# A change to a kernel

A Trainium2 kernel in raw Bass. Each change is traced through the code before it is run; then its result is given, and at the end why.

## The inputs

From the reference program:

~~~python
D_MODEL = 1024
BATCH = 1
SEQ = 256
DEPTH = 2
N_MIXERS = 2
N_A = (DEPTH + N_MIXERS - 1) // N_MIXERS
N_B = DEPTH // N_MIXERS
RWKV_HEAD = 64
RWKV_HEADS = D_MODEL // RWKV_HEAD
D_DECAY_LORA = max(32, int(round(1.8 * D_MODEL ** 0.5 / 32)) * 32)
D_AAA_LORA = max(32, int(round(1.8 * D_MODEL ** 0.5 / 32)) * 32)
D_MV_LORA = max(32, int(round(1.3 * D_MODEL ** 0.5 / 32)) * 32)
D_GATE_LORA = max(32, int(round(0.6 * D_MODEL ** 0.8 / 32)) * 32)
GN_EPS = RWKV_HEAD * 1e-5
ATT_HEADS = 16
ATT_HEAD_DIM = D_MODEL // ATT_HEADS
KV_LATENT = 128
IDX_HEADS = 8
IDX_DIM = 64
TOPK_MAX = 256
TOPK_DIV = 4
Q_BLOCK = 128
DSA_PROJ = ATT_HEADS * ATT_HEAD_DIM + KV_LATENT + IDX_HEADS * IDX_DIM + IDX_DIM + IDX_HEADS
REL_BUCKETS = 32
REL_MAX_DIST = 128
FFN_HIDDEN = -(-8 * D_MODEL // (3 * 256)) * 256
DEEPNORM_ALPHA = (2 * DEPTH) ** 0.25
DEEPNORM_BETA = (8 * DEPTH) ** -0.25
LN_EPS = 1e-5
DEPTH_2 = 4
N_MIXERS_2 = 3
N_FOX_LAYERS = (DEPTH_2 + 2) // 3
def setup_inputs(seed=0):
    out = dict(first_inputs(seed))
    for name, value in second_inputs(seed + 1).items():
        if name != "x":
            out[name + "_2"] = value
    return out
def setup_inputs(seed=0):
    import zlib
    import numpy as np
    out = dict(_drawn_inputs(seed))
    spreads = {}
    factors = {'rwkv_w1': 5.678,
     'rwkv_w2': 6.048,
     'rwkv_a1': 2.706,
     'rwkv_a2': 2.688,
     'rwkv_k_k': 5.525,
     'rwkv_k_a': 3.451,
     'rwkv_lnx_g': 4.338,
     'rwkv_lnx_b': 4.184,
     'dsa_kv_norm': 6.44,
     'fox_q_gain_2': 8.0,
     'fox_k_gain_2': 8.0,
     'gla_o_gain_2': 4.555,
     'gdn_o_gain_2': 5.702}
    for name, (base, spread) in spreads.items():
        noise = np.random.default_rng([zlib.crc32(name.encode()), seed]).standard_normal(out[name].shape)
        drawn = base * np.exp(spread * noise) if base else spread * noise
        out[name] = jnp.asarray(drawn.astype(out[name].dtype))
    for name, factor in factors.items():
        out[name] = (out[name] * factor).astype(out[name].dtype)
    return out
~~~

## The kernel

This version passes the check below. Parts that the changes do not touch are left out, as marked.

~~~python
from contextlib import ExitStack, contextmanager
import numpy as np
import concourse.bass as bass
from concourse import mybir
F32 = mybir.dt.float32
F32R = mybir.dt.float32r
U32 = mybir.dt.uint32
ALU = mybir.AluOpType
ACT = mybir.ActivationFunctionType
AX_X = mybir.AxisListType.X
P = 128
T = 256
NT = T // P
D = 1024
KD = D // P
COLS = 512
KG = 4
NRAW = 3
NSPL = 3
# ... lines 20 to 23 left out
RMS_EPS = 1e-6
# ... lines 25 to 52 left out
    where, at = {}, 0
# ... lines 54 to 57 left out
class Core:
# ... lines 59 to 61 left out
        _, self.where = constants()
        ncon = sum(w for _, w in self.where.values())
        base = 16640
        end = 229344
        self.at = base
        self.x = self.fixed("x_res", [P, NT, D])
        self.con = self.fixed("con", [P, ncon])
        self.cols = self.fixed("cols", [P, 384])
# ... lines 70 to 81 left out
        self.ps = ctx.enter_context(nc.psum_tensor("ps", [P, 8, COLS], F32))
        self.wsem = [ctx.enter_context(nc.semaphore(f"w_landed{i}")) for i in range(NRAW)]
        self.hi_done = ctx.enter_context(nc.semaphore("w_hi_done"))
        self.lo_done = ctx.enter_context(nc.semaphore("w_lo_done"))
        self.used = ctx.enter_context(nc.semaphore("w_split_used"))
        self.direct = ctx.enter_context(nc.semaphore("w_raw_used"))
        self.consts = ctx.enter_context(nc.semaphore("consts_loaded"))
        self.stored = ctx.enter_context(nc.semaphore("out_stored"))
        self.numbers, self.cleared = list(nc.free_semaphores), []
        self.chunks, self.jobs, self.mod = [], {}, {}
        self.issued = 0
        self.at_end = False
# ... lines 94 to 98 left out
    def place(self, name, shape, offset, dt=F32):
        n = int(np.prod(shape[1:])) * 4
        assert offset + n <= 229344, (name, offset, n)
        self.names += 1
        return self.nc.alloc_sbuf_tensor_at(f"{name}_{self.names}", shape, dt, offset=offset)
    def split_rings(self):
        return (self.place("w_hi", [P, NSPL, KG, COLS], self.hi_at, F32R),
                self.place("w_lo", [P, NSPL, KG, COLS], self.lo_at, F32R))
    def act_pair(self, at_hi=None, n=KD):
        hi = self.hth_at if at_hi is None else at_hi
        return (self.place("act_hi", [P, n, T], hi, F32R),
                self.place("act_lo", [P, n, T], hi + n * T * 4, F32R))
    def c(self, name, rows=P):
        at, w = self.where[name]
        return self.con[0:rows, at:at + w]
    def plan(self, name, w, blocks, direct=False):
        ktot = w.shape[0] // P
        job = []
        for cols in blocks:
# ... lines 118 to 149 left out
    def split_hi(self, act, hi, c):
        s = c["idx"] % NSPL
        act.wait_ge(self.wsem[c["slot"]], self.landed(c))
        if c["idx"] >= NSPL:
            act.wait_ge(self.used, c["idx"] - NSPL + 1)
        self.nc.scalar.copy(hi[:, s, 0:c["nk"], 0:c["width"]],
                            self.raw[:, c["slot"], 0:c["nk"], 0:c["width"]]).then_inc(self.hi_done, 1)
    def split_lo(self, dve, hi, lo, c):
        s = c["idx"] % NSPL
        dve.wait_ge(self.hi_done, c["idx"] + 1)
        if c["idx"] >= NSPL:
            dve.wait_ge(self.used, c["idx"] - NSPL + 1)
        self.nc.vector.tensor_tensor(lo[:, s, 0:c["nk"], 0:c["width"]], self.raw[:, c["slot"], 0:c["nk"], 0:c["width"]],
                                     hi[:, s, 0:c["nk"], 0:c["width"]].bitcast(F32), ALU.subtract).then_inc(self.lo_done, 1)
    def keep_warm(self, n, bank=3, moving=None):
# ... lines 165 to 187 stand in the diff
        sems = {}
        def sem(what):
            if what not in sems:
                sems[what] = nc.alloc_semaphore(f"{name}_{what}", num=self.numbers.pop(0))
            return sems[what]
        with nc.Block() as block:
            yield block, sem
        if not self.at_end:
# ... lines 196 to 199 left out
class Link:
    def __init__(self, eng, sem):
        self.eng, self.sem, self.n = eng, sem, 0
    def __call__(self, ins):
        self.n += 1
        ins.then_inc(self.sem, 1)
        self.eng.wait_ge(self.sem, self.n)
# ... lines 207 to 210 left out
MU, NORM_W, COND = 0, 48, 80
CONV, LN_G, LN_B, ADA_B = 128, 192, 224, 256
SH1, SC1, GT1, SH2, SC2, GT2 = range(6)
class Ada:
    def __init__(self, core, at, items, sums, turn, turn_at=0):
        self.core, self.items = core, items
        self.sums = core.ps[:, sums, :]
        self.turned = core.ps[:, turn, turn_at:turn_at + 4 * len(items)]
        self.part = [core.place("ada_part", [P, COLS], at + 2048 * i) for i in range(min(2, len(items)))]
    def pe_sums(self, pe, sem, n):
        core = self.core
# ... lines 222 to 232 left out
        core = self.core
# ... lines 234 to 239 left out
        core = self.core
# ... lines 241 to 246 left out
        core, nb = self.core, COLS // P
# ... lines 248 to 263 left out
    nc, a, ps = core.nc, core.a, core.ps
# ... lines 265 to 268 left out
    scale, bias = column(core, 0, SC1), column(core, 0, SH1)
# ... lines 270 to 291 left out
            nc.tensor.transpose(ps[:, 3, 0:KD], crow[0:KD, :], core.c("ident", KD)[:, 0:KD]).then_inc(sem("c_turned"), 1)
# ... lines 293 to 297 left out
                r = nc.tensor.transpose(ps[:, 2, i * P:i * P + n], rows[0:n, i, :], core.c("ident", n)[:, 0:n])
# ... lines 299 to 307 left out
                        r = nc.tensor.transpose(ps[:, 4 + b, j * T + t * P:j * T + t * P + P], core.x[:, t, k * P:k * P + P], core.c("ident"))
# ... lines 309 to 318 left out
                nc.scalar.copy(core.cols[:, i * P:i * P + n], ps[:, 2, i * P:i * P + n]).then_inc(sem("cols"), 1)
# ... lines 320 to 333 left out
            dve.wait_ge(sem("cols"), 3)
# ... lines 335 to 342 left out
class Source:
    def __init__(self, core, kind, at, src=None, scale=None, ln=None, mod=None, items=()):
        self.core, self.kind, self.src, self.scale, self.ln, self.mod = core, kind, src, scale, ln, mod
        self.hi, self.lo = core.act_pair()
# ... lines 347 to 357 left out
    def sync(self, sp, sem):
        if self.kind == "ln":
            l, i = self.ln
            sp.dma_start(self.gb[:, 0, :], self.core.a["ln_g"][l, i:i + 1, :].broadcast_to([P, D])).then_inc(sem("gb"), 16)
            sp.dma_start(self.gb[:, 1, :], self.core.a["ln_b"][l, i:i + 1, :].broadcast_to([P, D])).then_inc(sem("gb"), 16)
    def pool(self, pool, sem):
        nc, core = self.core.nc, self.core
        if self.kind == "plain":
            return
        pool.wait_ge(sem("ve"), NT)
        nc.gpsimd.tensor_tensor(self.rs, self.ve, core.c("mhalf")[:, 0:2], ALU.pow).then_inc(sem("rstd"), 1)
        if self.kind == "ln":
            pool.wait_ge(sem("xn"), NT)
# ... lines 371 to 377 left out
        nc, core = self.core.nc, self.core
# ... lines 379 to 387 left out
                nc.vector.tensor_scalar(self.ve[:, t:t + 1], self.mv[:, t, 1:2], LN_EPS, None, ALU.add).then_inc(sem("ve"), 1)
# ... lines 389 to 396 left out
            dve.wait_ge(sem("rstd"), 1)
# ... lines 398 to 400 left out
                dve.wait_ge(sem("ss"), t + 1)
                nc.vector.tensor_scalar(self.ve[:, t:t + 1], self.ss[:, t:t + 1], 1.0 / D, RMS_EPS, ALU.mult, ALU.add).then_inc(sem("ve"), 1)
    def act_squares(self, act, sem):
        nc, core = self.core.nc, self.core
# ... lines 405 to 407 left out
                                     accum_out=self.ss[:, t:t + 1]).then_inc(sem("ss"), 1)
    def act_norm(self, act, sem):
        nc, core = self.core.nc, self.core
# ... lines 411 to 415 left out
                                     bias=self.nm[:, t:t + 1]).then_inc(sem("xn"), 1)
    def pe(self, pe, sem):
        nc, core, ps = self.core.nc, self.core, self.core.ps
        frm = {"plain": self.src, "rms": core.x, "ln": self.xn if self.kind == "ln" else None}[self.kind]
# ... lines 420 to 426 left out
            pe.wait_ge(sem("xn"), NT)
# ... lines 428 to 431 left out
                    r = nc.tensor.transpose(ps[:, 4 + b, j * T + t * P:j * T + t * P + P], frm[:, t, k * P:k * P + P], core.c("ident"))
            r.then_inc(sem("turn"), 1)
# ... lines 434 to 436 left out
    def act_hi(self, act, sem, b):
        nc, ps = self.core.nc, self.core.ps
        act.wait_ge(sem("turn"), b + 1)
        frm = ps[:, 4 + b, :].rearrange("p (k t) -> p k t", t=T)
        if self.kind == "plain":
            nc.scalar.copy(self.hi[:, 2 * b:2 * b + 2, :], frm).then_inc(sem("xhi"), 2)
            return
        for j in range(2):
# ... lines 445 to 449 left out
            r.then_inc(sem("xhi"), 1)
    def dve_lo(self, dve, sem, b):
        nc, ps = self.core.nc, self.core.ps
        dve.wait_ge(sem("xhi"), 2 * b + 2)
        frm = ps[:, 4 + b, :].rearrange("p (k t) -> p k t", t=T)
        two = slice(2 * b, 2 * b + 2)
        if self.kind == "plain":
            nc.vector.tensor_tensor(self.lo[:, two, :], frm, self.hi[:, two, :].bitcast(F32), ALU.subtract).then_inc(sem("xlo"), 2)
        elif self.kind == "rms":
            for j in range(2):
                k = 2 * b + j
                nc.vector.scalar_tensor_tensor(self.lo[:, k, :], frm[:, j, :], self.scale[:, k:k + 1], self.hi[:, k, :].bitcast(F32),
                                               ALU.mult, ALU.subtract).then_inc(sem("xlo"), 1)
        else:
            for j in range(2):
                k = 2 * b + j
                nc.vector.tensor_scalar(self.full[:, k, :], frm[:, j, :], self.gs[:, k:k + 1], self.bs[:, k:k + 1],
                                        ALU.mult, ALU.add).then_inc(sem("xfull"), 1)
# ... lines 468 to 474 stand in the diff
            self.ada.act_part(act, sem, 0)
        self.act_norm(act, sem)
        for b in range(KD // 2):
            self.act_hi(act, sem, b)
            if b == 1:
                split(1)
        split(2)
        self.act_squares(act, sem)
    def dve_lead(self, dve, sem, split):
# ... lines 484 to 488 left out
        for b in range(KD // 2):
            self.dve_lo(dve, sem, b)
# ... lines 491 to 495 left out
def stage_project(core, name, src, evac, on, per_block=NT, side=None):
    nc = core.nc
    job = core.jobs[name]
    side = side or {}
    made = isinstance(src, Source)
    xh, xl = (src.hi, src.lo) if made else src
    chunks = [c for blk in job for c in blk]
    hi, lo = core.split_rings()
# ... lines 504 to 513 left out
                    evac(eng, n, lambda t: core.ps[:, 2 * (n % 2) + t, 0:job[n][0]["width"]], sem)
# ... lines 515 to 540 left out
                    pe.wait_ge(sem("taken"), per_block * (n - 1))
# ... lines 542 to 546 left out
        def _(act):
            steady(act, "act", lambda c: core.split_hi(act, hi, c),
                   (lambda split: src.act_lead(act, sem, split)) if made else None)
        @block.vector
        def _(dve):
            steady(dve, "dve", lambda c: core.split_lo(dve, hi, lo, c),
                   (lambda split: src.dve_lead(dve, sem, split)) if made else None)
        if made or ("pool", 0) in side:
            @block.gpsimd
            def _(pool):
                if made:
                    src.pool(pool, sem)
                if ("pool", 0) in side:
                    side["pool", 0](pool, sem)
def copy_out(core, dst, src):
    def evac(act, n, out, sem):
        if src.kind == "rms":
            act.wait_ge(sem("rstd"), 1)
        for t in range(NT):
            scale = src.rs[:, t:t + 1] if src.kind == "rms" else 1.0
            core.nc.scalar.activation(dst(n, t), out(t), ACT.Copy, scale=scale).then_inc(sem("taken"), 1)
    return evac
def residual_out(core, gated, at):
    nc = core.nc
    tmp = core.place("gy", [P, D // COLS, NT, COLS], at) if gated else None
    def evac(dve, n, out, sem):
        cols = slice(n * COLS, n * COLS + COLS)
        if gated:
            dve.wait_ge(sem("gates"), n + 1)
        for t in range(NT):
            if not gated:
                nc.vector.tensor_tensor(core.x[:, t, cols], core.x[:, t, cols], out(t), ALU.add).then_inc(sem("taken"), 1)
            else:
                nc.vector.tensor_tensor(tmp[:, n, t, :], out(t), core.gates[:, cols], ALU.mult).then_inc(sem("taken"), 1)
        if gated:
            dve.wait_ge(sem("taken"), n * NT + NT)
# ... lines 583 to 585 left out
def gate_sides(core, l, part):
    nc, ps = core.nc, core.ps
    cols = column(core, l, part)
    def spread(pe, sem):
        for h in range(2):
            for j in range(4):
                k = 4 * h + j
                r = nc.tensor.matmul(ps[:, 4 + h, j * P:j * P + P], cols[:, k:k + 1].broadcast_to([P, P]), core.c("ident"), start=True, stop=True)
            r.then_inc(sem("spread"), 1)
    def copied(act, sem):
        for h in range(2):
# ... lines 597 to 602 stand in the diff
    xc = core.place("ln_xc", [P, NT, D], core.s0 + 8192)
    bn = core.place("ln_bn", [P, NT, 2, 6], core.s0 + 16384)
    mv = core.place("ln_mv", [P, NT, 2], core.s0 + 16384 + 128)
    ve = core.place("ln_ve", [P, 2], core.s0 + 16384 + 160)
    rs = core.place("ln_rs", [P, 2], core.s0 + 16384 + 192)
    with core.stage(name) as (block, sem):
        @block.sync
        def _(sp):
            sp.dma_start(gb[:, 0, :], a["ln_g"][l, i:i + 1, :].broadcast_to([P, D])).then_inc(sem("gb"), 16)
            sp.dma_start(gb[:, 1, :], a["ln_b"][l, i:i + 1, :].broadcast_to([P, D])).then_inc(sem("gb"), 16)
        @block.tensor
        def _(pe):
            core.keep_warm(7)
        @block.gpsimd
        def _(pool):
            pool.wait_ge(sem("ve"), 2)
            nc.gpsimd.tensor_tensor(rs[:, :], ve[:, :], core.c("mhalf")[:, 0:2], ALU.pow).then_inc(sem("rstd"), 1)
# ... lines 620 to 628 left out
                nc.vector.tensor_scalar(ve[:, t:t + 1], mv[:, t, 1:2], LN_EPS, None, ALU.add).then_inc(sem("ve"), 1)
            dve.wait_ge(sem("rstd"), 1)
# ... lines 631 to 638 left out
def stage_ffn_in(core, l, src, gh, gl, at):
    nc, ps = core.nc, core.ps
    job = core.jobs[f"ffn_in{l}"]
    chunks = [c for blk in job for c in blk]
    hi, lo = core.split_rings()
# ... lines 644 to 646 left out
    with core.stage(f"ffn_in{l}") as (block, sem):
        @block.sync
        def _(sp):
            src.sync(sp, sem)
            core.issue(sp, chunks[-1]["g"] + 1 + NRAW)
        @block.gpsimd
        def _(pool):
            src.pool(pool, sem)
# ... lines 655 to 681 left out
            def high(n):
                act.wait_ge(sem("hturn"), n + 1)
                nc.scalar.copy(gh[:, 2 * n:2 * n + 2, :], ps[:, 4 + n % 2, :].rearrange("p (k t) -> p k t", t=T)).then_inc(sem("ghi"), 1)
# ... lines 685 to 696 left out
        def _(dve):
# ... lines 698 to 704 left out
            def low(n):
                dve.wait_ge(sem("ghi"), n + 1)
                nc.vector.tensor_tensor(gl[:, 2 * n:2 * n + 2, :], ps[:, 4 + n % 2, :].rearrange("p (k t) -> p k t", t=T),
                                        gh[:, 2 * n:2 * n + 2, :].bitcast(F32), ALU.subtract).then_inc(sem("glo"), 1)
            src.dve_lead(dve, sem, lambda m: core.split_lo(dve, hi, lo, chunks[m]))
# ... lines 710 to 717 left out
            low(nb - 2)
            low(nb - 1)
def ffn(core, l, items):
    gh = core.place("ffn_gh", [P, F // P, T], core.s0, F32R)
    gl = core.place("ffn_gl", [P, F // P, T], core.s0 + 22528, F32R)
    at = core.s0 + 2 * 22528
# ... lines 724 to 737 stand in the diff
    def __init__(self, core):
        o = core.s0
        self.r, self.k, self.v, self.lw, self.a, self.g = (
            core.place(n, [P, NT, D], o + 8192 * i) for i, n in enumerate(("r", "k", "v", "lw", "a", "g")))
        self.free = o + 6 * 8192
# ... lines 743 to 746 left out
def stage_rwkv_in(core, m, h, dx, xs, low_w):
    nc, a, ps = core.nc, core.a, core.ps
    w1, a1, g1 = low_w
    job = [blk for n in "rkv" for blk in core.jobs[f"rwkv_{n}"]]
    chunks = [c for blk in job for c in blk]
    per = len(chunks) // 3
    used = lambda n: chunks[n]["idx"] + 1
    hi, lo = core.split_rings()
    xh, xl = core.act_pair()
    part = [slice(q * KG, q * KG + KG) for q in range(2)]
    with core.stage("rwkv_in") as (block, sem):
# ... lines 758 to 771 left out
        def _(sp):
# ... lines 773 to 778 left out
            core.issue(sp, chunks[-1]["g"] + 1 + NRAW)
# ... lines 780 to 782 left out
        def _(pe):
            core.keep_warm(12, 3, core.x[:, 0, 0:COLS])
# ... lines 785 to 791 stand in the diff
            def operand(i, q):
                act.wait_ge(sem("xs"), KD * i + KG * q + KG)
                if i:
                    act.wait_ge(core.used, used(per * i - 2 + q))
                nc.scalar.copy(xh[:, part[q], :], xs[:, part[q], :]).then_inc(sem("xhi"), 1)
            def taken(n):
                act.wait_ge(core.used, used(2 * n + 1))
                for t in range(NT):
                    dst = (m.r, m.k, m.v)[n // 2][:, t, n % 2 * COLS:n % 2 * COLS + COLS]
                    nc.scalar.copy(dst, ps[:, 2 * (n % 2) + t, :]).then_inc(sem("taken"), 1)
            steps(lambda c: core.split_hi(act, hi, c), taken, operand, lambda i: None)
        @block.vector
        def _(dve):
            nc.vector.tensor_scalar(dx[:, :, 0:1], h[:, :, 0:1], -1.0, None, ALU.mult).then_inc(sem("diff"), 1)
            nc.vector.tensor_tensor(dx[:, :, 1:T], h[:, :, 0:T - 1], h[:, :, 1:T], ALU.subtract).then_inc(sem("diff"), 1)
# ... lines 807 to 809 left out
                    dve.wait_ge(sem("xhi"), 2 * i)
                    dve.wait_ge(sem("xlo"), 2 * i)
                mix(core, dve, sem, i if i < 3 else 4, dx, h, xs)
            def operand(i, q):
                dve.wait_ge(sem("xhi"), 2 * i + q + 1)
                if i:
                    dve.wait_ge(core.used, used(per * i - 2 + q))
                nc.vector.tensor_tensor(xl[:, part[q], :], xs[:, part[q], :], xh[:, part[q], :].bitcast(F32), ALU.subtract).then_inc(sem("xlo"), 1)
            steps(lambda c: core.split_lo(dve, hi, lo, c), lambda n: None, operand, mixed)
            mixed(3)
def stage_rwkv_lora(core, m, w, h, dx, xs, low_w, at, items):
    nc, a, ps = core.nc, core.a, core.ps
    w1, a1, g1 = low_w
    kk, rows, st = w["kk"], w["rows"], w["st"]
# ... lines 824 to 831 left out
    low = core.place("low", [P, 3, 2, T], at)
# ... lines 833 to 884 left out
                pe.wait_ge(sem("low"), (1, 2, 4)[i])
# ... lines 886 to 906 left out
            nc.scalar.copy(low[0:64, 0, 0, :], ps[0:64, 0, 0:T]).then_inc(sem("low"), 1)
            act.wait_ge(sem("down"), 2)
            nc.scalar.activation(low[0:64, 1, 0, :], ps[0:64, 1, 0:T], ACT.Tanh).then_inc(sem("low"), 1)
            act.wait_ge(sem("down"), 3)
            nc.scalar.activation(low[:, 2, 0, :], ps[:, 2, 0:T], ACT.Sigmoid).then_inc(sem("low"), 1)
            nc.scalar.activation(low[0:32, 2, 1, :], ps[0:32, 2, T:2 * T], ACT.Sigmoid).then_inc(sem("low"), 1)
# ... lines 913 to 925 left out
            nc.gpsimd.tensor_tensor(st[:, 32:64], st[:, 32:64], core.c("mhalf")[:, 0:32], ALU.pow).then_inc(sem("rn"), 1)
# ... lines 927 to 929 left out
    nc, a, ps = core.nc, core.a, core.ps
# ... lines 931 to 936 left out
        def _(sp):
            core.issue_mod(sp, items)
# ... lines 939 to 970 left out
        def _(pool):
            for t in range(NT):
                nc.gpsimd.tensor_tensor(A[:, t, :], A[:, t, :], kk[:, t, :], ALU.mult).then_inc(sem("kka"), 1)
# ... lines 974 to 1026 left out
        def _(sp):
            for i, n in enumerate(("rwkv_lnx_g", "rwkv_lnx_b")):
                sp.dma_start(rows[:, i, :], core.a[n].broadcast_to([P, D])).then_inc(sem("rows"), 16)
            core.issue_mod(sp, items)
# ... lines 1031 to 1528 left out
        def _(pool):
            pool.wait_ge(sem("ms"), 1)
            nc.gpsimd.tensor_tensor(st[:, 4:6], st[:, 2:4], core.c("mhalf")[:, 0:2], ALU.pow).then_inc(sem("rstd"), 1)
# ... lines 1532 to 1550 left out
        def _(sp):
            core.issue_mod(sp, items)
# ... lines 1553 to 1621 left out
        def _(sp):
            core.issue_mod(sp, items)
# ... lines 1624 to 1785 left out
    def _(sp, sem):
        sp.dma_start(w["grow"][0:1, :], a["fox_q_gain_2"][i:i + 1, :]).then_inc(sem("gain"), 16)
        sp.dma_start(w["grow"][1:2, :], a["fox_k_gain_2"][i:i + 1, :]).then_inc(sem("gain"), 16)
        sp.dma_start(fb[:, :], a["fox_b_f_2"][i:i + 1, :].broadcast_to([P, FH])).then_inc(sem("fb"), 16)
# ... lines 1790 to 1801 left out
    def _(act, sem):
        act.wait_ge(sem("f_abs"), 1)
        nc.scalar.activation(tmp[:, 1, :], tmp[:, 1, :], ACT.Exp, scale=-1.0).then_inc(sem("fe"), 1)
        act.wait_ge(sem("fe"), 1)
        nc.scalar.activation(tmp[:, 1, :], tmp[:, 1, :], ACT.Ln, bias=core.c("ones")[:, 0:1]).then_inc(sem("fe"), 1)
    @on("dve", 2)
    def _(dve, sem):
        dve.wait_ge(sem("fe"), 2)
        dve.wait_ge(sem("f"), 3)
        nc.vector.tensor_tensor(fl, tmp[:, 0, :], tmp[:, 1, :], ALU.subtract).then_inc(sem("lf"), 1)
    @on("pe", 2)
    def _(pe, sem):
        pe.wait_ge(sem("lf"), 1)
        pe.wait_ge(sem("ntri"), 2)
        nc.tensor.matmul(ps[0:FH, 6, 0:T], lf[:, 0, :], w["ntri"][:, :], start=True, stop=False)
        nc.tensor.matmul(ps[0:FH, 6, P:T], lf[:, 1, :], w["ntri"][:, 0:P], start=False, stop=True).then_inc(sem("ncum_mm"), 1)
    @on("act", 3)
    def _(act, sem):
        act.wait_ge(sem("ncum_mm"), 1)
        nc.scalar.copy(w["ncum"][0:FH, :], ps[0:FH, 6, 0:T]).then_inc(sem("ncum"), 1)
    @on("dve", 0)
    def _(dve, sem):
        nc.vector.tensor_copy(w["ntri"][:, 0:P], core.c("neg_tri")).then_inc(sem("ntri"), 1)
        nc.vector.memset(w["ntri"][:, P:T], -1.0).then_inc(sem("ntri"), 1)
    @on("pe", 1)
    def _(pe, sem):
        pe.wait_ge(sem("gain"), 32)
        nc.tensor.transpose(ps[:, 7, 0:2], w["grow"][0:2, :], core.c("ident", 2)[:, 0:2]).then_inc(sem("gt"), 1)
# ... lines 1830 to 1897 left out
def stage_fox_attend(core, w, i):
# ... lines 1899 to 1901 left out
    with core.stage(f"fox{i}_attend") as (block, sem):
# ... lines 1903 to 1940 left out
        def _(dve):
# ... lines 1942 to 1954 left out
            def scaled(n):
# ... lines 1956 to 1960 left out
                cols = slice(g * COLS, g * COLS + COLS)
# ... lines 1962 to 1968 left out
            for n, (t, g) in enumerate(units):
                if n + 1 < len(units):
                    top(n + 1)
                dve.wait_ge(sem("turn"), n + 1)
# ... lines 1973 to 1979 left out
        def _(act):
            nc.scalar.activation(w["z"][:, :, :], w["z"][:, :, :], ACT.Silu).then_inc(sem("z"), 1)
            for n, (t, g) in enumerate(units):
                nk = P * (t + 1)
                act.wait_ge(sem("nmax"), n + 1)
                for j in range(4):
# ... lines 1986 to 1992 stand in the diff
        nonlocal at
        w[name] = core.place(name, shape, at)
# ... lines 1995 to 1998 left out
    for n, name in enumerate("qkvz"):
        w[name] = proj[:, :, FH + n * D:FH + n * D + D]
    w["o"] = w["q"]
    def dst(b, t):
        return proj[:, t, b * wide:min(b * wide + wide, FOX_N)]
    for name, shape in (("st", [P, 64]), ("gains", [P, 2]), ("fb", [P, FH]), ("lf", [P, NT, FH]), ("tmp", [P, 2, NT * FH]),
# ... lines 2005 to 2018 stand in the diff
def gla_sides(core, w, i):
# ... lines 2020 to 2023 left out
    def on(eng, n):
# ... lines 2025 to 2028 left out
    def _(pool, sem):
        nc.gpsimd.memset(up[0:32, :], 0.0).then_inc(sem("blank"), 1)
        pool.wait_ge(sem("blank"), 1)
        nc.gpsimd.dma_start(up[0:16, :], a["gla_w_gate_up_2"][i]).then_inc(sem("up"), 16)
        nc.gpsimd.dma_start(up[32:33, :], a["gla_b_gate_2"][i:i + 1, :]).then_inc(sem("up"), 16)
    @on("dve", 0)
    def _(dve, sem):
        nc.vector.memset(glt[0:32, :], 0.0).then_inc(sem("one"), 1)
        nc.vector.memset(glt[32:33, :], 1.0).then_inc(sem("one"), 1)
    @on("pe", 1)
    def _(pe, sem):
        pe.wait_ge(sem("taken"), NT)
        for t in range(NT):
            r = nc.tensor.transpose(ps[0:16, 4, t * P:t * P + P], gl[:, t, :], core.c("ident"))
        r.then_inc(sem("glt_mm"), 1)
    @on("act", 1)
    def _(act, sem):
        act.wait_ge(sem("glt_mm"), 1)
        act.wait_ge(sem("one"), 2)
        nc.scalar.copy(glt[0:16, :], ps[0:16, 4, 0:T]).then_inc(sem("glt"), 1)
    @on("pe", 2)
    def _(pe, sem):
        pe.wait_ge(sem("glt"), 1)
        pe.wait_ge(sem("up"), 32)
        for t in range(NT):
            nc.tensor.matmul(ps[:, 5 + t, :], glt[0:33, t * P:t * P + P], up[0:33, :], start=True, stop=True).then_inc(sem("gate"), 1)
# ... lines 2055 to 2071 left out
    def _(dve, sem):
        for t in range(NT):
            dve.wait_ge(sem("ln"), t + 1)
            nc.vector.scalar_tensor_tensor(la[:, t, :], ps[:, 5 + t, :], 0.0, tmp[:, t, :], ALU.min, ALU.subtract).then_inc(sem("la"), 1)
# ... lines 2076 to 2110 left out
    def _(act, sem):
        for b in range(LH):
            act.wait_ge(sem("qk_turn"), b + 1)
            nc.scalar.copy((qt, kt)[b // 2][:, 2 * (b % 2):2 * (b % 2) + 2, :], ps[:, 4 + b, :].rearrange("p (k t) -> p k t", t=T)).then_inc(sem("qk_out"), 1)
    return side
def stage_gla_tiles(core, w, i):
# ... lines 2117 to 2119 left out
    with core.stage(f"gla{i}_tiles") as (block, sem):
        @block.sync
        def _(sp):
            sp.dma_start(rows[:, :], core.a["gla_o_gain_2"][i:i + 1, :].broadcast_to([P, LV])).then_inc(sem("gain"), 16)
# ... lines 2124 to 2156 left out
        def _(pool):
            pool.wait_ge(sem("ms"), 1)
            nc.gpsimd.tensor_tensor(st[:, 8:16], st[:, 8:16], core.c("mhalf")[:, 0:8], ALU.pow).then_inc(sem("rstd"), 1)
        @block.vector
        def _(dve):
# ... lines 2162 to 2172 left out
            dve.wait_ge(sem("sq"), 1)
            by_head = lambda x: x[:, :, :].rearrange("p i (h j) -> p (i h) j", j=LV)
            link(nc.vector.reduce_sum(st[:, 0:8], by_head(w["sq"]), axis=AX_X))
            nc.vector.tensor_scalar(st[:, 8:16], st[:, 0:8], 1.0 / LV, RMS_EPS, ALU.mult, ALU.add).then_inc(sem("ms"), 1)
            dve.wait_ge(sem("rstd"), 1)
            link(nc.vector.tensor_tensor(by_head(o), by_head(o), bc_in(st[:, 8:16], LV), ALU.mult))
            dve.wait_ge(sem("gain"), 16)
# ... lines 2180 to 2186 stand in the diff
        nonlocal at
        w[name] = core.place(name, shape, at)
# ... lines 2189 to 2193 left out
    for name, n in (("gl", 16), ("q", COLS), ("k", COLS), ("v", D), ("z", D)):
        w[name] = proj[:, :, c0:c0 + n]
        c0 += n
    def dst(b, t):
        return proj[:, t, b * wide:min(b * wide + wide, GLA_N)]
    for name, shape in (("glt", [33, T]), ("up", [33, COLS]), ("la", [P, NT, COLS]), ("tmp", [P, NT, COLS]), ("ep", [P, NT, COLS]),
                        ("en", [P, NT, COLS]), ("across", [P, LH]), ("qt", [P, LH, T]), ("kt", [P, LH, T])):
# ... lines 2201 to 2213 stand in the diff
GDN_N = CONV_N + VH * P + 2 * VH
CK = CONV_N // P
def gdn_sides(core, w, i):
# ... lines 2217 to 2219 left out
    def turn(pe, sem, c):
        pe.wait_ge(sem("taken"), NT * (c + 2))
# ... lines 2222 to 2431 left out
def stage_gdn_mid(core, w, i):
# ... lines 2433 to 2444 left out
    with core.stage(f"gdn{i}_mid") as (block, sem):
        @block.sync
        def _(sp):
            sp.dma_start(w["rows"][:, :], core.a["gdn_o_gain_2"][i:i + 1, :].broadcast_to([P, P])).then_inc(sem("gain"), 16)
        @block.tensor
        def _(pe):
            def turn(s, t, bank):
                for h in range(QH):
                    c0 = (s * QH + h) * P
                    r = nc.tensor.transpose(ps[:, bank, h * P:h * P + P], u[:, t, c0:c0 + P], core.c("ident"))
                r.then_inc(sem("turn"), 1)
# ... lines 2456 to 2650 left out
        def _(dve):
# ... lines 2652 to 2736 left out
            gated(0, 1)
            root(1, 0)
# ... lines 2739 to 2745 stand in the diff
        nonlocal at
        w[name] = core.place(name, shape, at)
# ... lines 2748 to 2755 left out
    def dst(b, t):
        return proj[:, t, b * wide:min(b * wide + wide, GDN_N)]
# ... lines 2758 to 2763 left out
    part = at
    put("nrow", [VH, T])
# ... lines 2766 to 2775 stand in the diff
    put("bv", [P, NT, D])
# ... lines 2777 to 2783 stand in the diff
    return -(-n // -(-n // COLS) // 16) * 16 if n % 16 == 0 else -(-n // -(-n // COLS) // 8) * 8
def in_blocks(n):
    tail, w = n % COLS, in_width(n)
    first = [[(n - tail, tail), (0, w - tail)]]
    return first + [[(at - tail, min(w, n - at))] for at in range(w, n, w)]
# ... lines 2789 to 2818 left out
def program(nc, a, only=None):
    with ExitStack() as ctx:
# ... lines 2821 to 2824 left out
        first, later, last = mod[0:early], mod[early:len(mod) // 2 + early], mod[len(mod) // 2 + early:]
        inner = mod[11:12], mod[23:24]
        later, last = [m for m in later + last[0:1] if m not in inner[0]], last[1:-1]
        plan_weights(core, first, later, last, inner)
        if core.on("mix0"):
            rwkv(core, first, later)
        if core.on("ffn0"):
            ffn(core, 0, inner[0])
        if core.on("mix1"):
            dsa(core, last)
# ... lines 2835 to 2844 stand in the diff
    "rwkv_lnx_b", "rwkv_w_out", "dsa_w_in", "dsa_kv_norm", "dsa_w_uk", "dsa_w_uv", "dsa_w_out", "rel_bias", "norm_w_2",
    "fox_w_in_2", "fox_b_f_2", "fox_q_gain_2", "fox_k_gain_2", "fox_w_out_2", "gla_w_in_2", "gla_w_gate_up_2",
# ... lines 2847 to 2865 left out
~~~

## The check

Each version is built for the chip and then run in the instruction-level simulator with its race detector on. The run must end, and the outputs must be finite and agree with the reference within bounds. A version can fail by a data race, a semaphore race, a deadlock, NaN or inf, wrong values, a read of memory that it has not written, or a refusal by the build. The simulator fills memory that was never written with NaN and refuses most reads of bytes that still belong to an earlier tile. The race detector takes semaphore waits and drains, with what follows from them, as order. Queue order serves between TensorE's matmuls and transposes, except in the row-tile case below; on another engine it does not order a compute instruction's write after an earlier compute instruction's read, whatever the distance. It also counts as data races, when nothing orders them, two engines on one PSUM bank and 32-partition quadrant, reads included; two matmuls from different row tiles of one tiling mode into one bank and quadrant; and two Pool instructions in which different Q7 cores both read or both write the same 16 partitions, the cores being counted from each operand's start partition. A wait on an engine's compute instruction covers its earlier compute instructions. Most reads of SBUF or PSUM bytes last written under another tensor's name are refused, padding included.

## Change 1, to the kernel above

~~~diff
--- before.py
+++ after.py
@@ -165,23 +165,39 @@
         moving = self.con[:, 0:COLS] if moving is None else moving
         for _ in range(n):
             self.nc.tensor.matmul(self.ps[:, bank, :], self.c("ident"), moving, start=True, stop=True)
-    def mm_block(self, pe, blk, hi, lo, xh, xl, out, ready=None):
-        nc = self.nc
+    def products(self, c, j, t, hi, lo, xh, xl, out, start, stop):
+        nc, s, w, k, tok = self.nc, c["idx"] % NSPL, c["width"], c["k0"] + j, slice(t * P, t * P + P)
+        nc.tensor.matmul(out(t)[:, 0:w], xh[:, k, tok], hi[:, s, j, 0:w], start=start, stop=False)
+        nc.tensor.matmul(out(t)[:, 0:w], xh[:, k, tok], lo[:, s, j, 0:w], start=False, stop=False)
+        return nc.tensor.matmul(out(t)[:, 0:w], xl[:, k, tok], hi[:, s, j, 0:w], start=False, stop=stop)
+    def mm_block(self, pe, blk, hi, lo, xh, xl, out, ready=None, stop=True):
         for c in blk:
-            if ready is not None:
-                ready(c["k0"] + c["nk"])
             pe.wait_ge(self.lo_done, c["idx"] + 1)
-            s, w = c["idx"] % NSPL, c["width"]
-            for t in range(NT):
+            for t in range(NT):
+                if ready is not None:
+                    ready(t, c["k0"] + c["nk"])
                 for j in range(c["nk"]):
-                    k = c["k0"] + j
-                    first = c is blk[0] and j == 0
-                    last = c is blk[-1] and j == c["nk"] - 1
-                    tok = slice(t * P, t * P + P)
-                    nc.tensor.matmul(out(t)[:, 0:w], xh[:, k, tok], hi[:, s, j, 0:w], start=first, stop=False)
-                    nc.tensor.matmul(out(t)[:, 0:w], xh[:, k, tok], lo[:, s, j, 0:w], start=False, stop=False)
-                    r = nc.tensor.matmul(out(t)[:, 0:w], xl[:, k, tok], hi[:, s, j, 0:w], start=False, stop=last)
+                    r = self.products(c, j, t, hi, lo, xh, xl, out, c is blk[0] and j == 0,
+                                      stop and c is blk[-1] and j == c["nk"] - 1)
             r.then_inc(self.used, 1)
+    def mm_tiles(self, pe, blk, hi, lo, xh, xl, out, tail, tile0=None, ready=None, between=None):
+        head, tail = blk[:len(blk) - tail], blk[len(blk) - tail:]
+        self.mm_block(pe, head, hi, lo, xh, xl, out, ready, stop=False)
+        for t in range(NT):
+            for i, c in enumerate(tail):
+                if t == 0:
+                    pe.wait_ge(self.lo_done, c["idx"] + 1)
+                if ready is not None:
+                    ready(t, c["k0"] + c["nk"])
+                for j in range(c["nk"]):
+                    end = c is tail[-1] and j == c["nk"] - 1
+                    r = self.products(c, j, t, hi, lo, xh, xl, out, not head and i == 0 and j == 0, end)
+                    if j == c["nk"] - 1 and t == NT - 1:
+                        r.then_inc(self.used, 1)
+                    elif end and tile0 is not None:
+                        r.then_inc(tile0, 1)
+                    if between is not None:
+                        between(t, i, j)
     @contextmanager
     def stage(self, name):
         nc = self.nc
@@ -468,7 +484,7 @@
             dve.wait_ge(sem("xfull"), 2 * b + 2)
             nc.vector.tensor_tensor(self.lo[:, two, :], self.full[:, two, :], self.hi[:, two, :].bitcast(F32), ALU.subtract).then_inc(sem("xlo"), 2)
     def ready(self, pe, sem):
-        return lambda k: pe.wait_ge(sem("xlo"), k)
+        return lambda t, k: pe.wait_ge(sem("xlo"), k)
     def act_lead(self, act, sem, split):
         split(0)
         if self.ada:
@@ -597,6 +613,226 @@
             act.wait_ge(sem("spread"), h + 1)
             nc.scalar.copy(core.gates[:, h * COLS:h * COLS + COLS], ps[:, 4 + h, :]).then_inc(sem("gates"), 1)
     return {("pe", 0): spread, ("act", 0): copied}
+class Splits:
+    def __init__(self, core, names):
+        self.core = core
+        self.hi, self.lo = core.split_rings()
+        self.chunks = [c for name in names for blk in core.jobs[name] for c in blk]
+        self.at = {c["g"]: n for n, c in enumerate(self.chunks)}
+        self.done = {"act": 0, "dve": 0}
+    def first(self, blk):
+        return self.at[blk[0]["g"]]
+    def last(self, blk):
+        return self.at[blk[-1]["g"]]
+    def act(self, act, n):
+        while self.done["act"] < min(n, len(self.chunks)):
+            self.core.split_hi(act, self.hi, self.chunks[self.done["act"]])
+            self.done["act"] += 1
+    def dve(self, dve, n):
+        while self.done["dve"] < min(n, len(self.chunks)):
+            self.core.split_lo(dve, self.hi, self.lo, self.chunks[self.done["dve"]])
+            self.done["dve"] += 1
+class Turned:
+    def __init__(self, core, src):
+        self.core, self.src = core, src
+        self.hi, self.lo = core.act_pair()
+    def pe(self, pe, sem):
+        nc, ps = self.core.nc, self.core.ps
+        for b in range(KD // 2):
+            for j in range(2):
+                for t in range(NT):
+                    k = 2 * b + j
+                    r = nc.tensor.transpose(ps[:, 4 + b, j * T + t * P:j * T + t * P + P], self.src[:, t, k * P:k * P + P], self.core.c("ident"))
+            r.then_inc(sem("y_turn"), 1)
+        self.core.keep_warm(3)
+    def act_hi(self, act, sem, b):
+        act.wait_ge(sem("y_turn"), b + 1)
+        frm = self.core.ps[:, 4 + b, :].rearrange("p (k t) -> p k t", t=T)
+        self.core.nc.scalar.copy(self.hi[:, 2 * b:2 * b + 2, :], frm).then_inc(sem("y_hi"), 1)
+    def dve_lo(self, dve, sem, b):
+        dve.wait_ge(sem("y_hi"), b + 1)
+        frm = self.core.ps[:, 4 + b, :].rearrange("p (k t) -> p k t", t=T)
+        two = slice(2 * b, 2 * b + 2)
+        self.core.nc.vector.tensor_tensor(self.lo[:, two, :], frm, self.hi[:, two, :].bitcast(F32),
+                                          ALU.subtract).then_inc(sem("y_lo"), 1)
+    def ready(self, pe, sem):
+        return lambda t, k: pe.wait_ge(sem("y_lo"), k // 2)
+class Out:
+    def __init__(self, core, split, job, src):
+        self.core, self.split, self.job, self.src = core, split, job, src
+        self.e0, self.e1 = split.last(job[0]), split.last(job[1])
+    def sync(self, sp, sem):
+        self.core.issue(sp, self.job[-1][-1]["g"] + 1)
+        sp.wait_ge(sem("y_turn"), KD // 2)
+    def pe(self, pe, sem, between=None):
+        core, s, y = self.core, self.split, self.src
+        y.pe(pe, sem)
+        core.mm_block(pe, self.job[0], s.hi, s.lo, y.hi, y.lo, lambda t: core.ps[:, t, :], y.ready(pe, sem))
+        core.mm_tiles(pe, self.job[1], s.hi, s.lo, y.hi, y.lo, lambda t: core.ps[:, 2 + t, :], 2, sem("y_tile0"), None, between)
+    def act(self, act, sem):
+        for b in range(KD // 2):
+            if b % 2 == 0:
+                self.split.act(act, 1 + b // 2)
+            self.src.act_hi(act, sem, b)
+        self.split.act(act, self.e1 + 2)
+    def dve(self, dve, sem):
+        for b in range(KD // 2):
+            if b % 2 == 0:
+                self.split.dve(dve, 1 + b // 2)
+            self.src.dve_lo(dve, sem, b)
+        self.split.dve(dve, self.e1 + 1)
+        dve.wait_ge(self.core.used, self.job[0][-1]["idx"] + 1)
+        for t in range(NT):
+            self.residual(dve, sem, 0, t)
+        self.split.dve(dve, self.e1 + 2)
+    def residual(self, dve, sem, n, t):
+        x = self.core.x[:, t, n * COLS:n * COLS + COLS]
+        self.core.nc.vector.tensor_tensor(x, x, self.core.ps[:, 2 * n + t, :], ALU.add).then_inc(sem("x"), 1)
+    def tile(self, dve, sem, t):
+        if t == 0:
+            dve.wait_ge(sem("y_tile0"), 1)
+        else:
+            dve.wait_ge(self.core.used, self.job[1][-1]["idx"] + 1)
+        self.residual(dve, sem, 1, t)
+class Rms:
+    def __init__(self, core, out, job, scale, at):
+        self.core, self.out, self.job, self.scale, self.split = core, out, job, scale, out.split
+        self.hi, self.lo = core.act_pair()
+        self.squares = core.place("squares", [P, NT, D], at + 8192)
+        st = core.place("nstat", [P, 64], at + 16384)
+        self.ve, self.rs, self.ss = st[:, 0:2], st[:, 2:4], st[:, 4:6]
+    def turn(self, pe, sem, t):
+        core, nc, ps = self.core, self.core.nc, self.core.ps
+        pe.wait_ge(sem("x"), NT + t + 1)
+        for h in range(2):
+            for j in range(4):
+                k = 4 * h + j
+                r = nc.tensor.transpose(ps[:, 4 + 2 * t + h, j * P:j * P + P], core.x[:, t, k * P:k * P + P], core.c("ident"))
+            r.then_inc(sem("xturn"), 1)
+    def pe(self, pe, sem):
+        core, s = self.core, self.split
+        def first(t, i, j):
+            if (t, i, j) == (1, 0, 1):
+                self.turn(pe, sem, 0)
+        def second(t, i, j):
+            if (t, i, j) == (0, 0, 1):
+                self.turn(pe, sem, 1)
+        self.out.pe(pe, sem, first)
+        core.mm_tiles(pe, self.job[0], s.hi, s.lo, self.hi, self.lo, lambda t: core.ps[:, t, :], 2, None,
+                      lambda t, k: pe.wait_ge(sem("xlo"), 2 * t + k // 4), second)
+    def high(self, act, sem, t, h):
+        tok = slice(t * P, t * P + P)
+        act.wait_ge(sem("xturn"), 2 * t + h + 1)
+        for j in range(4):
+            k = 4 * h + j
+            self.core.nc.scalar.activation(self.hi[:, k, tok], self.core.ps[:, 4 + 2 * t + h, j * P:j * P + P], ACT.Copy,
+                                           scale=self.scale[:, k:k + 1]).then_inc(sem("xhi"), 1)
+    def low(self, dve, sem, t, h):
+        tok = slice(t * P, t * P + P)
+        dve.wait_ge(sem("xhi"), 8 * t + 4 * h + 4)
+        for j in range(4):
+            k = 4 * h + j
+            r = self.core.nc.vector.scalar_tensor_tensor(self.lo[:, k, tok], self.core.ps[:, 4 + 2 * t + h, j * P:j * P + P],
+                                                         self.scale[:, k:k + 1], self.hi[:, k, tok].bitcast(F32), ALU.mult, ALU.subtract)
+        r.then_inc(sem("xlo"), 1)
+    def act(self, act, sem):
+        first = self.split.first(self.job[0])
+        self.out.act(act, sem)
+        self.high(act, sem, 0, 0)
+        self.high(act, sem, 0, 1)
+        self.split.act(act, first + 2)
+        self.high(act, sem, 1, 0)
+        self.high(act, sem, 1, 1)
+        for t in range(NT):
+            self.core.nc.scalar.activation(self.squares[:, t, :], self.core.x[:, t, :], ACT.Square,
+                                           accum_out=self.ss[:, t:t + 1]).then_inc(sem("ss"), 1)
+    def dve(self, dve, sem):
+        first = self.split.first(self.job[0])
+        self.out.dve(dve, sem)
+        self.out.tile(dve, sem, 0)
+        self.low(dve, sem, 0, 0)
+        self.low(dve, sem, 0, 1)
+        self.out.tile(dve, sem, 1)
+        self.split.dve(dve, first + 2)
+        self.low(dve, sem, 1, 0)
+        self.low(dve, sem, 1, 1)
+        for t in range(NT):
+            dve.wait_ge(sem("ss"), t + 1)
+            self.core.nc.vector.tensor_scalar(self.ve[:, t:t + 1], self.ss[:, t:t + 1], 1.0 / D, RMS_EPS, ALU.mult, ALU.add).then_inc(sem("ve"), 1)
+    def pool(self, pool, sem):
+        pool.wait_ge(sem("ve"), NT)
+        self.core.nc.gpsimd.tensor_tensor(self.rs, self.ve, self.core.c("mhalf")[:, 0:2], ALU.pow).then_inc(sem("rstd"), 1)
+def stage_seam(core, before, name, scale, at, dst, side):
+    nc, ps = core.nc, core.ps
+    prev, y = before
+    job = core.jobs[name]
+    split = Splits(core, (prev, name))
+    head = Rms(core, Out(core, split, core.jobs[prev], Turned(core, y)), job, scale, at)
+    with core.stage(f"{prev}_{name}") as (block, sem):
+        def run(who, n, eng):
+            if (who, n) in side:
+                side[who, n](eng, sem)
+        @block.sync
+        def _(sp):
+            head.out.sync(sp, sem)
+            run("sync", 0, sp)
+            core.issue(sp, job[-1][-1]["g"] + 1 + NRAW)
+        @block.tensor
+        def _(pe):
+            head.pe(pe, sem)
+            run("pe", 0, pe)
+            for n in range(1, len(job)):
+                if n >= 2:
+                    pe.wait_ge(sem("taken"), NT * (n - 1))
+                core.mm_block(pe, job[n], split.hi, split.lo, head.hi, head.lo, lambda t: ps[:, 2 * (n % 2) + t, :])
+                run("pe", n, pe)
+        @block.scalar
+        def _(act):
+            head.act(act, sem)
+            act.wait_ge(sem("rstd"), 1)
+            for n, blk in enumerate(job):
+                split.act(act, split.last(blk) + NSPL)
+                act.wait_ge(core.used, blk[-1]["idx"] + 1)
+                for t in range(NT):
+                    nc.scalar.activation(dst(n, t), ps[:, 2 * (n % 2) + t, 0:blk[0]["width"]], ACT.Copy,
+                                         scale=head.rs[:, t:t + 1]).then_inc(sem("taken"), 1)
+                run("act", n, act)
+        @block.vector
+        def _(dve):
+            head.dve(dve, sem)
+            for n, blk in enumerate(job):
+                split.dve(dve, split.last(blk) + NSPL)
+                run("dve", n, dve)
+        @block.gpsimd
+        def _(pool):
+            head.pool(pool, sem)
+            run("pool", 0, pool)
+def stage_last(core, before):
+    prev, y = before
+    split = Splits(core, (prev,))
+    out = Out(core, split, core.jobs[prev], Turned(core, y))
+    core.at_end = True
+    with core.stage("last") as (block, sem):
+        @block.sync
+        def _(sp):
+            dst = core.a["out"].rearrange("a (i p) d -> p (a i) d", p=P)
+            core.issue(sp, out.job[-1][-1]["g"] + 1)
+            for n, t in ((0, 0), (0, 1), (1, 0), (1, 1)):
+                cols = slice(n * COLS, n * COLS + COLS)
+                sp.wait_ge(sem("x"), NT * n + t + 1)
+                sp.dma_start(dst[:, t, cols], core.x[:, t, cols]).then_inc(core.stored, 16)
+            sp.wait_ge(core.stored, 64)
+        @block.tensor
+        def _(pe):
+            out.pe(pe, sem)
+        @block.scalar
+        def _(act):
+            out.act(act, sem)
+        @block.vector
+        def _(dve):
+            out.dve(dve, sem)
+            out.tile(dve, sem, 0)
+            out.tile(dve, sem, 1)
 def stage_ln(core, name, l, i):
     nc, a = core.nc, core.a
     gb = core.place("ln_gb", [P, 2, D], core.s0)
@@ -724,14 +960,6 @@
     src = Source(core, "ln", at, ln=(l, 0), mod=(l, SH2, SC2), items=items)
     stage_ffn_in(core, l, src, gh, gl, at + 24576 + 256)
     stage_project(core, f"ffn_out{l}", (gh, gl), residual_out(core, True, at), "dve", side=gate_sides(core, l, GT2))
-def stage_store(core):
-    nc, a = core.nc, core.a
-    core.at_end = True
-    with core.stage("store") as (block, sem):
-        @block.sync
-        def _(sp):
-            sp.dma_start(a["out"].rearrange("a (i p) d -> p (a i) d", p=P), core.x[:, :, :]).then_inc(core.stored, 16)
-            sp.wait_ge(core.stored, 16)
 H64 = 16
 GN_EPS = 64 * 1e-5
 class RwkvMemory:
@@ -785,7 +1013,7 @@
             for n, blk in enumerate(job):
                 if n >= 2:
                     pe.wait_ge(sem("taken"), NT * (n - 1))
-                ready = (lambda k: pe.wait_ge(sem("xlo"), n // 2 * 2 + k // KG)) if n % 2 == 0 else None
+                ready = (lambda t, k: pe.wait_ge(sem("xlo"), n // 2 * 2 + k // KG)) if n % 2 == 0 else None
                 core.mm_block(pe, blk, hi, lo, xh, xl, lambda t: ps[:, 2 * (n % 2) + t, :], ready)
         @block.scalar
         def _(act):
@@ -1986,7 +2214,7 @@
                     nc.scalar.activation(lg[:, n % 2, j, 0:nk], lg[:, n % 2, j, 0:nk], ACT.Exp,
                                          bias=mx[:, 16 + 4 * n + j:17 + 4 * n + j],
                                          accum_out=sm[:, 4 * n + j:4 * n + j + 1]).then_inc(sem("exp"), 1)
-def fox(core, layer, i):
+def fox(core, layer, i, before):
     at = core.s0
     w = {}
     def put(name, shape):
@@ -2005,14 +2233,18 @@
                         ("grow", [2, P]), ("ntri", [P, T]), ("qt", [P, KD, T]), ("kt", [P, KD, T]),
                         ("ncum", [FH, T]), ("gate0", [P, FH, P]), ("gate1", [P, FH, T])):
         put(name, shape)
-    src = Source(core, "rms", at, scale=core.cols[:, NORM_W + layer * KD:NORM_W + layer * KD + KD])
-    w["sq"] = src.xn
+    scale = core.cols[:, NORM_W + layer * KD:NORM_W + layer * KD + KD]
+    w["sq"] = core.place("sq", [P, NT, D], at)
     assert at + SOURCE_BYTES <= core.s1
-    stage_project(core, f"fox_in{i}", src, copy_out(core, dst, src), "act", side=fox_sides(core, w, i))
+    if before is None:
+        src = Source(core, "rms", at, scale=scale)
+        stage_project(core, f"fox_in{i}", src, copy_out(core, dst, src), "act", side=fox_sides(core, w, i))
+    else:
+        stage_seam(core, before, f"fox_in{i}", scale, at, dst, fox_sides(core, w, i))
     for name, shape in (("lg", [P, 2, 4, T]), ("mx", [P, 32]), ("sm", [P, 32]), ("pt", [P, 2, NT, 4, P])):
         put(name, shape)
     stage_fox_attend(core, w, i)
-    stage_project(core, f"fox_out{i}", Source(core, "plain", None, src=w["o"]), residual_out(core, False, None), "dve")
+    return f"fox_out{i}", w["o"]
 LH = 4
 LV = 256
 GLA_N = 3 * D + 16
@@ -2180,7 +2412,7 @@
             link(nc.vector.tensor_tensor(by_head(o), by_head(o), bc_out(rows[:, :], NT * LH), ALU.mult))
             dve.wait_ge(sem("z"), 1)
             link(nc.vector.tensor_tensor(o[:, :, :], o[:, :, :], w["z"][:, :, :], ALU.mult))
-def gla(core, layer, i):
+def gla(core, layer, i, before):
     at = core.s0
     w = {}
     def put(name, shape):
@@ -2201,13 +2433,13 @@
         put(name, shape)
     part = at
     assert at + SOURCE_BYTES <= core.s1
-    src = Source(core, "rms", at, scale=core.cols[:, NORM_W + layer * KD:NORM_W + layer * KD + KD])
-    stage_project(core, f"gla_in{i}", src, copy_out(core, dst, src), "act", side=gla_sides(core, w, i))
+    scale = core.cols[:, NORM_W + layer * KD:NORM_W + layer * KD + KD]
+    stage_seam(core, before, f"gla_in{i}", scale, at, dst, gla_sides(core, w, i))
     at = part
     for name, shape in (("at", [P, NT, LH, P]), ("state", [P, LH, LV]), ("sq", [P, NT, D]), ("rows", [P, LV]), ("st", [P, 16])):
         put(name, shape)
     stage_gla_tiles(core, w, i)
-    stage_project(core, f"gla_out{i}", Source(core, "plain", None, src=w["o"]), residual_out(core, False, None), "dve")
+    return f"gla_out{i}", w["o"]
 QH = 4
 VH = 8
 CONV_N = 2 * QH * P + VH * P
@@ -2739,7 +2971,7 @@
             root(1, 1)
             gated(1, 0)
             gated(1, 1)
-def gdn(core, layer, i):
+def gdn(core, layer, i, before):
     at = core.s0
     w = {}
     def put(name, shape):
@@ -2766,10 +2998,9 @@
     put("ut", [P, 2, 4, T + 3])
     put("acc", [P, 2, 4, T])
     assert at + SOURCE_BYTES <= core.s1
-    src = Source(core, "rms", at, scale=core.cols[:, NORM_W + layer * KD:NORM_W + layer * KD + KD])
-    w["row_bc"], w["sq"] = src.xn[:, :, :].rearrange("p i (h t) -> p (i h) t", t=T), src.full
-    w["sq"] = src.full[:, :, :].rearrange("p (i k) t -> p i (k t)", i=NT)
-    stage_project(core, f"gdn_in{i}", src, copy_out(core, dst, src), "act", side=gdn_sides(core, w, i))
+    scale = core.cols[:, NORM_W + layer * KD:NORM_W + layer * KD + KD]
+    w["row_bc"], w["sq"] = core.place("row_bc", [P, VH, T], at), core.place("sq", [P, NT, D], at + 8192)
+    stage_seam(core, before, f"gdn_in{i}", scale, at, dst, gdn_sides(core, w, i))
     at = part
     put("qkt", [P, 2 * QH, T])
     put("kdec", [P, VH, P])
@@ -2777,7 +3008,7 @@
     put("sq", [P, NT, D])
     w["mid_at"] = at
     stage_gdn_mid(core, w, i)
-    stage_project(core, f"gdn_out{i}", Source(core, "plain", None, src=w["o"]), residual_out(core, False, None), "dve")
+    return f"gdn_out{i}", w["o"]
 def blocks(n, at=0):
     return [(at + c, min(COLS, n - c)) for c in range(0, n, COLS)]
 def in_width(n):
@@ -2835,10 +3066,11 @@
         if core.on("ffn1"):
             ffn(core, 1, inner[1])
             stage_ln(core, "ln11", 1, 1)
+        before = None
         for layer in range(4):
             if core.on(f"sec{layer}"):
-                (fox, gla, gdn)[layer % 3](core, layer, layer // 3)
-        stage_store(core)
+                before = (fox, gla, gdn)[layer % 3](core, layer, layer // 3, before)
+        stage_last(core, before)
 _INS = [
     "x", "c", "ada_w", "ada_b", "ln_g", "ln_b", "ffn_w_in", "ffn_w_out", "rwkv_mu", "rwkv_w_rkv", "rwkv_w0", "rwkv_w1",
     "rwkv_w2", "rwkv_a0", "rwkv_a1", "rwkv_a2", "rwkv_g1", "rwkv_g2", "rwkv_k_k", "rwkv_k_a", "rwkv_r_k", "rwkv_lnx_g",
~~~

### Trace

**Step 1. Hunks in order.**
- `products`, `mm_block`, `mm_tiles`: the three-product matmul is factored out; `ready` takes `(t, k)`; a tile-major tail is added. Touches `used`, `lo_done`, `tile0`.
- `Source.ready` and the rwkv lambda take the new signature.
- `Splits`, `Turned`, `Out`, `Rms`, `stage_seam`, `stage_last`: an output projection is merged with the next input projection. Banks 0..7, two `act_pair` placements over the same bytes, semaphores `y_turn`, `y_hi`, `y_lo`, `y_tile0`, `x`, `xturn`, `xhi`, `xlo`, `ss`, `ve`, `rstd`, `taken`.
- `stage_store` goes, with its full-x DMA and `stored` 16.
- `fox`, `gla`, `gdn` take `before`, return `(name, w["o"])`, and place `sq`, `row_bc` themselves.
- `program` threads `before` and ends with `stage_last`.

**Step 2. `mm_block`.** `r.then_inc(self.used, 1)` stays inside `for c`, one per chunk. `ready(t, ...)` now precedes each tile; the old lambdas ignore t, so waits only repeat. With an empty `head` the loop body never runs and r is never needed. Callers in the left-out lines (stage_project, stage_ffn_in) cannot be checked for the new signature; `Source.ready` matches it.

**Step 3. Chunk numbering.** With KD = 8 and KG = 4 a block has 2 chunks. Count the out job as chunks 0..3 (e1 = 3), the next job from 4. Job[1] in `mm_tiles(..., 2, ...)` has tail = chunks 2, 3 and no head. Start at t, i=0, j=0; stop at i=1, j=3: one group per bank (2, then 3). At t=0 the end takes the `elif` and increments `y_tile0`; at t=1 `j == nk-1` gives `used` for chunk 2, then chunk 3. `y_tile0` totals 1, as awaited.

**Step 4. Can the split ring lock?** Act: chunk 0 before `act_hi(0)`, chunk 1 before `act_hi(2)`, then through chunk 4. Chunk 3 waits for `used` 1 and chunk 4 for `used` 2, both given by job[0], which needs only `lo_done` 2 and `y_lo` 4. DVE splits the same two between its `dve_lo` calls, then 2 and 3, waits for `used` 2, does two residuals, splits 4. Chunk 2 is not released until PE's t=1, but nothing before that needs it: chunk 5 waits for `used` 3, and both engines reach it later (act after `high(0,1)`, DVE after `tile(1)`, which waits for `used` 4). PE's demand for chunk 5 comes after `turn(1)`, which wants `x` 4 from that same `tile(1)`. No cycle.

**Step 5. SP.** It issues to chunk 3, waits for `y_turn` 4, runs the side, then issues the rest. The y transposes depend on no weight, so chunk 4 arrives. The y_turn wait also keeps the side's DMAs (`grow`, `fb`) off bytes where the old y may lie. The body of `issue` is left out.

**Step 6. First half's PSUM.** y transposes fill banks 4..7; act reads after `y_turn` b+1, DVE after `y_hi` b+1, so act on bank 5 meets DVE on bank 4. `keep_warm(3)` writes bank 3 on PE before job[1] restarts it. Job[0] writes banks 0, 1 after `y_lo` 2 and 4. DVE reads 0, 1 after `used` 2 while PE writes bank 2. `tile(0)` reads bank 2 after `y_tile0` while PE is in bank 3: different banks.

**Step 7. Does `turn(0)` collide or come early?** It is called at (1,0,1) and waits `x` >= 3. DVE increments in the order (n0,t0), (n0,t1), (n1,t0); 3 means x tile 0 is whole and banks 0, 1 have been read. It writes banks 4, 5, whose readers finished by `y_lo` 4. The open group in bank 3 is not in the zero region of those transposes: the Trainium skill's PSUM page limits clearing to the bank and quadrants written. `turn(1)` waits for `x` 4 and writes 6, 7, also free.

**Step 8. The two names on the activation bytes.** `Turned.hi` and `Rms.hi` share an address. Does `high(0, h)` overwrite what job[1] still reads? It writes only tokens 0..127 of each k; PE is in t=1, reading tokens 128..255. Its wait on `xturn` 1 covers all t=0 matmuls. `low(0, h)` waits for `xhi` 4 and 8, behind the same point. `high(1, h)` waits for `xturn` 3, issued after job[1] ended, as does `low(1, h)` through `xhi` 12 and 16. No byte is read under the stale name: the next block waits `xlo` >= 2t + k//4, i.e. 1, 2 for t=0 and 3, 4 for t=1, exactly the increments of `low`.

**Step 9. Second half's PSUM.** Head block t=0 starts in bank 0 after `x` 3; t=1 in bank 1, also read. Block 1 of the new job writes banks 2, 3, after `x` 4. Block 2 waits for `taken` 2. Act reads bank 4 then 5; DVE reads bank 4 after `xhi` 4, bank 5 after `xhi` 8, and in tile 1 bank 6 after 12, bank 7 after 16. No shared bank at once. Sides on banks 4..7 start on PE after `xlo` 4.

**Step 10. Statistics.** Square reads x after `xturn` 4, which implies `x` 4. DVE takes `ss`, Pool waits `ve` 2 and writes `rs`, act waits `rstd` 1 before scaling. All three column slices are written before they are read. `squares` covers at+8192..at+16384, `nstat` follows. GDN's `w["sq"]` shares bytes with `squares`, but DVE has waited for `ss` 2, Pool for `ve`, act for `rstd`, each before any of its own sides runs. PE writes no SBUF.

**Step 11. Side scheduling.** At n=0 both splitters run to count 8, so chunks 6, 7 need `used` 4, 5, met by `head.pe`. In general block n+1 is fully split before side n, since `last + NSPL` reaches last+2, which needs `used` only to last. Thus even a PE side waiting for block n's `taken` meets it. GLA: PE side 1 waits for `taken` NT, side 2 for `glt` and `up`; these flow. Most GDN side lines are left out, as is whether any hidden side waits for an old count of `turn` or `xlo`; printed ones do not.

**Step 12. Does anything write y's bytes early?** y is read only by PE's first transposes. `squares`, `dst`, Pool's `memset` of `up`, DVE's `ntri` and `glt` all come after `xturn` or later events, hence after `y_turn`.

**Step 13. `stage_last`.** `split.act` and `split.dve` are capped by `min(n, len)`. The four DMAs wait for x 1, 2, 3, 4 in the residuals' order, write disjoint quarters, and 4×16 = 64 matches. HBM rows stay contiguous in d. `Out.sync` is not called, but the same issue stands there.

**Step 14. Legality.** Each DVE residual or low has one PSUM tensor; Pool touches SBUF only; F32R outputs and bitcasts follow the kernel's typed forms, and each matmul stays within one bank of 512 columns. Semaphore numbers grow per stage; the pool's recycling is left out.

**Step 15. Weighing.** No printed line gives a fault. The riskiest access is `high(0, h)` over `Turned.hi` while job[1] still runs; the token slice and `act.wait_ge(sem("xturn"), 2 * t + h + 1)` close it. What remains is hidden: sides relying on old semaphore counts, and semaphore numbers. The forecast is a pass.

Verdict before the run: it passes the check (chance of passing: 83 in 100).

### Result

The version passed the check. It also gave the right result on a Trainium2 chip.

## Why change 1 passed

A near version failed with a data race:

~~~text
PsumBankConflict: PSUM bank conflict (core 0): DVE READ(ps) and the earlier Activation READ(ps) both use PSUM bank 4, partitions 0-31, and nothing orders them: the earlier instruction is Activation instruction #534 and engine DVE is only synchronized with Activation instructions through #531.
Prior Instruction I-9361 : ACT Activation out=[dt.float32r@act_hi_187_8729_set+768:[[2048, 128], [1, 128]]] in=[dt.float32@ps_set+2432:[[4096, 128], [1, 128]], 0, dt.float32@cols_51_set+59:[[384, 128], [1, 1]], 0] func=ActivationFunctionType.Copy  update:S[fox_out0_gla_in0_xhi]++1
[cut]
~~~

From that version to this one:

~~~diff
--- before.py
+++ after.py
@@ -730,7 +730,7 @@
     def low(self, dve, sem, t, h):
         tok = slice(t * P, t * P + P)
+        dve.wait_ge(sem("xhi"), 8 * t + 4 * h + 4)
         for j in range(4):
             k = 4 * h + j
-            dve.wait_ge(sem("xhi"), 8 * t + 4 * h + j + 1)
             r = self.core.nc.vector.scalar_tensor_tensor(self.lo[:, k, tok], self.core.ps[:, 4 + 2 * t + h, j * P:j * P + P],
                                                          self.scale[:, k:k + 1], self.hi[:, k, tok].bitcast(F32), ALU.mult, ALU.subtract)
~~~

The easiest place to break is bank 4 in `Rms`, where two engines read the same transposed x. `high` has Activation read it four times, once per `j`, and each read increments `xhi`. `low` then has DVE read the same four column blocks. The passing version puts `dve.wait_ge(sem("xhi"), 8 * t + 4 * h + 4)` before the loop, so for t=0, h=0 DVE starts only after `xhi` 4, when Activation has left the bank.

The near version waited inside the loop for `8 * t + 4 * h + j + 1`. At j=0 that is `xhi` 1, which is enough for the data in `hi` but not for the bank. The message shows this: the Activation read is at `ps_set+2432`, which is 4 × 512 + 384, so bank 4, j=3. That is instruction #534, while DVE is synchronized only through #531, three instructions earlier, so the DVE read is likely j=0.

The rule is that two engines may not be on one bank and 32-partition quadrant unordered, reads included. It comes from the message, and the Trainium skill's PSUM page says the same, with measured ScalarE-read against VectorE-read collisions on trn2. The near version on a chip: not run.

The trace in hindsight. The forecast was right. Steps 8 and 9 decided it. Step 9's "DVE reads bank 4 after `xhi` 4, bank 5 after `xhi` 8", then 12 and 16 for banks 6 and 7, is exactly the order the near version lacked; the recount gives the same values. Steps 2, 5, 11 and 14 left callers of the new `ready`, the body of `issue`, the GDN side waits and semaphore recycling open, all on left-out lines; the pass settles these for the run checked.

To carry over. When one engine reads a PSUM bank in several pieces and a second engine reads the same bank, check that the second waits for the first engine's last read of the bank, not just for the piece of data it needs.
